# A change to a kernel

A Trainium2 kernel in raw Bass. Each change is traced through the code before it is run; then its result is given, and at the end why.

## The inputs

From the reference program:

~~~python
D_MODEL = 2048
BATCH = 1
SEQ = 256
DEPTH = 1
DEC_BATCH = 8
DEC_SEQ = 4
PAST_LEN = 1024
PAGE_SIZE = 128
HEAD_DIM_A = 128
N_HEADS_A = D_MODEL // 256
C_A = N_HEADS_A * HEAD_DIM_A
IDX_HEADS = 8
IDX_DIM = 64
TOPK_MAX = 256
Q_BLOCK = 32
HEAD_B = 64
N_HEADS_B = D_MODEL // 128
C_B = N_HEADS_B * HEAD_B
D_DECAY = 64
D_AAA = 64
D_GATE = 160
LNX_EPS = 64e-5
D_FF = -(-8 * D_MODEL // (3 * 256)) * 256
ROPE_THETA = 500000.0
ROPE_FRACTION = 4
NORM_EPS = 1e-6
COLS_A = [C_A, C_A, C_A, IDX_HEADS * IDX_DIM, IDX_DIM, IDX_HEADS, D_MODEL, D_MODEL]
COLS_B = [C_B, C_B, C_B, D_DECAY, D_AAA, D_GATE]
N_IN_A = 3 * C_A + IDX_HEADS * IDX_DIM + IDX_DIM + IDX_HEADS + 2 * D_MODEL
N_IN_B = 3 * C_B + D_DECAY + D_AAA + D_GATE
kernel_name = 'hybrid_dsa_rwkv7_decoder_step'
~~~

The reference program's inputs, by name, type and shape:

~~~text
x_prompt: float32 [1, 256, 2048]
x_sample: float32 [8, 4, 2048]
cache_k: float32 [1, 80, 128, 8, 128]
cache_v: float32 [1, 80, 128, 8, 128]
cache_kidx: float32 [1, 80, 128, 64]
state_wkv: float32 [1, 8, 16, 64, 64]
state_shift: float32 [1, 8, 2048]
page_table: int32 [8, 8]
g_mix: float32 [1, 2048]
w_in: float32 [1, 2048, 11112]
mu_b: float32 [1, 3360]
w0: float32 [1, 1024]
w2: float32 [1, 64, 1024]
a0: float32 [1, 1024]
a2: float32 [1, 64, 1024]
g2: float32 [1, 160, 1024]
k_k: float32 [1, 1024]
k_a: float32 [1, 1024]
r_k: float32 [1, 16, 64]
lnx_w: float32 [1, 1024]
lnx_b: float32 [1, 1024]
w_pa: float32 [1, 1024, 2048]
w_pb: float32 [1, 1024, 2048]
w_o: float32 [1, 2048, 2048]
g_ffn: float32 [1, 2048]
w_gate: float32 [1, 2048, 5632]
w_up: float32 [1, 2048, 5632]
w_down: float32 [1, 5632, 2048]
g_final: float32 [2048]
~~~

## The kernel

This version passes the check below. Parts that the changes do not touch are left out, as marked.

~~~python
from contextlib import ExitStack
import numpy as np
import concourse.bass as bass
from concourse import mybir
F32 = mybir.dt.float32
I32 = mybir.dt.int32
ALU = mybir.AluOpType
ACT = mybir.ActivationFunctionType
AX = mybir.AxisListType
P = 128
DM, SEQ, NB, NS, PAST, PAGE = 2048, 256, 8, 4, 1024, 128
NSAMP = NB * NS
NT = SEQ + NSAMP
NX = NT + NB
KT = DM // P
HA, DH = 8, 128
IH, IDIM = 8, 64
HB, DB = 16, 64
CT = HB * DB // P
# ... lines 20 to 79 left out
    b, tt = np.arange(NSAMP) // NS, np.arange(NSAMP) % NS
# ... lines 81 to 89 left out
def program(nc, wst, wdn, xT, cst_d, prm_d, lora_d, kT_d, v_d, ki_d, wkv_d, pt_d, o_y, o_k, o_v, o_ki, o_wkv,
            o_shift, o_wkvs):
    with ExitStack() as ctx:
        def sb(name, shape, dt=F32):
            return ctx.enter_context(nc.sbuf_tensor(name, shape, dt))
        sems = {}
        def sem(name):
            if name not in sems:
                sems[name] = ctx.enter_context(nc.semaphore(name))
            return sems[name]
# ... lines 100 to 102 left out
        ar = sb("arena", [P, 35520])
# ... lines 104 to 108 left out
        def p_(name, j, n=1):
            at, w = PRM[name]
            return prm[:, at + j:at + j + n]
        def area(at, *shape):
            n = int(np.prod(shape))
            v = ar[:, at:at + n]
            if len(shape) == 2:
                v = v.rearrange("p (a b) -> p a b", b=shape[1])
            if len(shape) == 3:
                v = v.rearrange("p (a b c) -> p a b c", b=shape[1], c=shape[2])
            return v
        R, K, VP = area(0, CT, NT), area(2304, CT, NT), area(4608, CT, CH + NT)
        V = VP[:, :, CH:]
        AA, DEC, KK, BV = area(7168, CT, NT), area(9472, CT, NT), area(11776, CT, NT), area(14080, CT, NT)
# ... lines 123 to 127 left out
        YT = area(33216, CT, NT)
# ... lines 129 to 148 left out
        def sml(*shape):
            n = int(np.prod(shape))
            v = small[:, sm_at[0]:sm_at[0] + n]
            sm_at[0] += n
            if len(shape) == 2:
                v = v.rearrange("p (a b) -> p a b", b=shape[1])
            if len(shape) == 3:
                v = v.rearrange("p (a b c) -> p a b c", b=shape[1], c=shape[2])
# ... lines 157 to 159 left out
        ps = [ctx.enter_context(nc.psum_tensor(f"ps{i}", [P, 512], F32)) for i in range(8)]
        rows_d = nc.dram_tensor("sample_rows", (6, NSAMP, HB * DB), F32)
# ... lines 162 to 165 left out
        yrow_d = nc.dram_tensor("sample_y", (NSAMP, HB * DB), F32)
# ... lines 167 to 172 left out
        GL, TI, TMP = area(18432, CH, CH), area(19456, CH, CH), area(20480, CH, CH)
        SAR, SBK = area(16384, CT, 64), area(16896, CT, 2, 64)
        SGR, STI = area(17920, CT, 64), area(18432, CT, CH)
# ... lines 176 to 184 stand in the diff
        VR = area(2304, 2, HA * DH)
        VS = area(29184, HA * DH)
        G2 = area(9472, 2, 1024)
        YM, YD, Y2 = area(11520, CT, NT), area(13824, CT, NT), area(11520, CT, NT)
# ... lines 189 to 208 left out
        class Chain:
# ... lines 210 to 215 left out
            def enter(self, turn, per):
                self.n0, self.per, self.off = self.n, per, turn * per
            def leave(self, turns):
                assert self.n - self.n0 == self.per, (self.n - self.n0, self.per)
                self.n, self.off = self.n0 + self.per * turns, 0
        def settle(eng):
# ... lines 222 to 227 stand in the diff
            sp.dma_start(cst[:, :], cst_d).then_inc(sem("const_in"), 16)
            sp.dma_start(prm[:, :], prm_d).then_inc(sem("const_in"), 16)
            sp.dma_start(hT[:, :, NT:NX], xT[:, :, NT:NX]).then_inc(sem("const_in"), 16)
            sp.dma_start(ptab[:, :], pt_d).then_inc(sem("const_in"), 16)
            sp.dma_start(LORA, lora_d[0]).then_inc(sem("lora_in"), 16)
            def unit(slot, u):
                sp.dma_start(ring[:, slot].rearrange("p k c -> p (k c)"),
                             wst[bass.ds(u, 1)].rearrange("a p n -> p (a n)")).then_inc(sem(f"w_in{slot}"), 16)
            def down_unit(slot, u):
                sp.dma_start(ring[:, slot].rearrange("p k c -> p (k c)")[:, 0:FQ * P],
                             wdn[bass.ds(u, 1)].rearrange("a p n -> p (a n)")).then_inc(sem(f"w_in{slot}"), 16)
            def units(a, b, load, shift=0):
                turns = (b - a) // 4
                if turns:
                    with sp.Fori(0, turns) as i:
                        for s in range(4):
                            sp.wait_ge(sem("unit_read"), i * 4 + (a + s - 3))
                            load((a + s) % 4, i * 4 + (a + s - shift))
                for u in range(a + 4 * turns, b):
                    sp.wait_ge(sem("unit_read"), u - 3)
# ... lines 248 to 251 left out
            def k_page(b, p):
                page = sp.value_load(ptab[0:1, bass.ds(b * NPG + p, 1)], min_val=0, max_val=POOL - 1)
                sp.dma_start(KP[:, p], kT_d[bass.ds(page, 1)].rearrange("a p n -> p (a n)")).then_inc(
                    sem(f"k_in{p // 4}"), 16)
            def v_page(b, p):
# ... lines 257 to 263 stand in the diff
            sp.wait_ge(sem("wkv_out"), 16)
            for p in range(NPG):
                v_page(0, p)
            with sp.Fori(0, NB - 1) as b:
                sp.wait_ge(sem("ss_done"), b + 1)
                settle(sp)
                for p in range(NPG):
                    k_page(b + 1, p)
                sp.wait_ge(sem("pv_done"), b + 1)
                settle(sp)
# ... lines 274 to 277 left out
            sp.wait_ge(sem("y_done"), 1)
            sp.dma_start(o_y, SQ2).then_inc(sem("y_out"), 16)
            sp.wait_ge(sem("y_out"), 16)
            for name, n in (("shift_out", 1), ("v_out", 1), ("k_out", 1), ("ki_out", 1), ("wkv_out", 1),
                            ("wkvs_out", 2)):
                sp.wait_ge(sem(name), 16 * n)
        @block.tensor
        def _(pe):
            mm, tr = nc.tensor.matmul, nc.tensor.transpose
            ident, ones, blk = c_("ident"), c_("ones"), c_("blk")
# ... lines 288 to 317 left out
            pe.sem_inc(sem("bank_free"), 2)
            pe.sem_inc(sem("chunk_done"), 1)
# ... lines 320 to 333 left out
            for j in range(CT):
# ... lines 335 to 337 left out
                mm(ps[2 + j % 4][:, 0:NT], blk, BV[:, j, :], start=True, stop=True).then_inc(sem("norm"), 1)
# ... lines 339 to 353 left out
                ins.then_inc(sem("rows"), 1)
# ... lines 355 to 412 left out
            def chunk(i, s):
# ... lines 414 to 428 left out
                pe.wait_ge(sem("state"), n + 1)
# ... lines 430 to 466 left out
            pe.wait_ge(sem("state"), NCH + 1)
# ... lines 468 to 473 left out
            ins.then_inc(sem("vrows"), 1)
            pe.wait_ge(sem("vrows_out"), 6)
            def pscore(n):
# ... lines 477 to 479 left out
                mm(ps[2 + n % 2][:, 0:SEQ], Q[:, h, qt * P:(qt + 1) * P], KA[:, h, 0:SEQ],
                   start=True, stop=True).then_inc(sem("ps_done"), 1)
            def pturn(n):
                pe.wait_ge(sem("pp_done"), n + 1)
                if n >= 2:
                    pe.wait_ge(sem("pt_out"), n - 1)
                for k in range(2):
                    ins = tr(ps[4 + n % 2][:, k * P:(k + 1) * P], PP[:, n % 2, k * P:(k + 1) * P], ident)
                ins.then_inc(sem("pt_done"), 1)
            def pvalue(n):
                qt, h = n // HA, n % HA
                pe.wait_ge(sem("pt_out"), n + 1)
                if n >= 2:
                    pe.wait_ge(sem("oa_prompt"), n - 1)
                for k in range(2):
                    ins = mm(ps[6 + n % 2][:, 0:P], VR[:, k, h * P:(h + 1) * P], PT[:, n % 2, k, :],
# ... lines 496 to 539 stand in the diff
                n = i * 4 + s
                pe.wait_ge(sem("qb_done"), n + 1)
                pe.wait_ge(sem("sel_done"), n + 1)
# ... lines 543 to 545 left out
                settle(pe)
                for j in range(4):
                    mm(ps[2][32 * j:32 * j + 32, 0:2 * P + NSAMP], SEL[0:NSAMP, :], MSK[0:NSAMP, j, :],
                       start=True, stop=False, skip_group_check=True)
                for h in range(HA):
                    mm(ps[2][0:32, 2 * P:2 * P + NSAMP], QZH[:, h, :], KA[:, h, SEQ:NT], start=False, stop=(h == HA - 1),
                       skip_group_check=True)
                for h in range(HA):
                    for j in range(4):
                        ins = mm(ps[2][32 * j:32 * j + 32, 0:2 * P], QZH[:, h, :],
# ... lines 556 to 563 left out
                settle(pe)
                for j in range(4):
                    ins = mm(ps[3][32 * j:32 * j + 32, P:P + 1], NMR[0:1, :], ones[0:1, 0:1], start=True, stop=True)
# ... lines 567 to 651 left out
        def _(act):
            fn = nc.scalar.activation
# ... lines 654 to 693 left out
                act.wait_ge(sem("rows"), a + 1)
# ... lines 695 to 706 left out
            act.sem_inc(sem("sidx_relu"), 3)
            with act.Fori(0, NB // 2) as i:
                ch.enter(i, 4)
                for s in range(2):
# ... lines 711 to 715 left out
                    fn(WSB[0:NSAMP, s, :], WS[0:NSAMP, bass.ds(i * 2 * NS + s * NS, NS)], ACT.Copy).then_inc(
                        sem("qs_done"), 1)
                    act.wait_ge(sem("sidx"), b + 1)
                    for half in range(2):
                        fn(RL[0:NSAMP, half * 512:(half + 1) * 512], ps[2 + half][0:NSAMP, :], ACT.Relu).then_inc(
                            sem("sidx_relu"), 1)
                    fn(RL[0:NSAMP, PAST:PAST + NS], ps[4][0:NSAMP, 0:NS], ACT.Relu).then_inc(sem("sidx_relu"), 1)
# ... lines 723 to 729 left out
            with act.Fori(0, 6) as i:
                for s in range(4):
                    act.wait_ge(sem("unit_read"), i * 4 + (U_QKV + s + 1))
                    fn(qkv[:, bass.ds(i * 4 + s, 1), :].rearrange("p a n -> p (a n)"), ps[(U_QKV + s) % 2][:, 0:NT],
                       ACT.Copy).then_inc(sem("bank_free"), 1)
# ... lines 735 to 740 left out
            def stage_b(c):
# ... lines 742 to 744 left out
                for a in range(2):
                    fn(SV[:, :, a, :], VP[:, :, bass.ds(c * CH, 2 * CH)], ACT.Copy).then_inc(sem("sv_done"), 1)
            def stage_inverse(c):
                for a in range(2):
                    act.dma_start(STI[64 * a:64 * a + CH].rearrange("p a b -> p (a b)"),
                                  inv_d[bass.ds(c, 1), a].rearrange("a s j t -> s (a j t)")).then_inc(
                        sem("sti_in"), 16)
            def stage_a(c):
                act.dma_start(SAR.rearrange("p a b -> p (a b)"),
                              arbk_d[0][bass.ds(c, 1)].rearrange("a p n -> p (a n)")).then_inc(sem("sar_in"), 16)
                act.dma_start(SGR.rearrange("p a b -> p (a b)"),
                              gram_d[bass.ds(c, 1)].rearrange("a p n -> p (a n)")).then_inc(sem("sgr_in"), 16)
            def chunk(i, s):
                n = i * 4 + s
                act.wait_ge(sem("turned"), n + 1)
                for q in range(4):
                    a, half = q % 2, q // 2
                    fn(UV[64 * a + CH:64 * a + 64, half * 4:half * 4 + 4, :],
                       ps[2 + half][64 * a + CH:64 * a + 64, :].rearrange("p (j a c) -> p j a c", a=2, c=64)[:, :, a, :],
                       ACT.Copy).then_inc(sem("turned_out"), 1)
# ... lines 765 to 767 left out
                fn(XS[0:CH], ps[2][0:CH, :].rearrange("p (h i) -> p h i", i=64), ACT.Copy).then_inc(sem("x_out"), 1)
                act.wait_ge(sem("u_done"), n + 1)
                fn(UV[0:CH], ps[4][0:CH, :].rearrange("p (h i) -> p h i", i=64), ACT.Copy).then_inc(sem("u_out"), 1)
                stage_inverse(nxt)
                act.wait_ge(sem("chunk_done"), n + 2)
                fn(YT[:, :, bass.ds(i * 4 * CH + s * CH, CH)],
                   ps[6][:, 0:CT * CH].rearrange("p (j t) -> p j t", t=CH), ACT.Copy).then_inc(
# ... lines 775 to 777 left out
                fn(GA[:, bass.ds(n, 1), :].rearrange("p a n -> p (a n)"), ps[(U_GA + s) % 2][:, 0:NT],
                   ACT.Copy).then_inc(sem("bank_free"), 1)
            act.sem_inc(sem("y_out_of_bank"), 1)
            stage_b(0)
            stage_inverse(0)
            stage_a(0)
            with act.Fori(0, 2) as i:
# ... lines 785 to 790 stand in the diff
                        sem("vrows_out"), 1)
            act.wait_ge(sem("v_out"), 16)
# ... lines 793 to 808 stand in the diff
                    fn(PT[:, m % 2, :, :], ps[4 + m % 2][:, 0:2 * P].rearrange("p (k q) -> p k q", q=P),
                       ACT.Copy).then_inc(sem("pt_out"), 1)
            def sequence(i, s):
# ... lines 812 to 817 left out
                fn(QZD, Q[:, :, bass.ds(nxt, NS)], ACT.Copy, scale=SCALE).then_inc(sem("qb_done"), 1)
                act.wait_ge(sem("nmx_done"), n + 1)
                fn(ER, ps[2][:, 0:2 * P + NSAMP], ACT.Exp, bias=NMX, accum_out=SUMC).then_inc(sem("ex_done"), 1)
                act.wait_ge(sem("unit_read"), n + (U_GA + 9))
                fn(GA[:, bass.ds(n + 8, 1), :].rearrange("p a n -> p (a n)"), ps[(U_GA + s) % 2][:, 0:NT],
                   ACT.Copy).then_inc(sem("bank_free"), 1)
                slot = (U_GA + 12 + s) % 4
                act.dma_start(ring[:, slot].rearrange("p k c -> p (k c)"),
                              wst[bass.ds(i * 4 + (U_GA + 12 + s), 1)].rearrange("a p n -> p (a n)")).then_inc(
                    sem(f"w_in{slot}"), 16)
                act.wait_ge(sem("pv_done"), n + 1)
                fn(OR[:, 512:], ps[6][:, :], ACT.Copy).then_inc(sem("or_done"), 1)
            act.wait_ge(sem("oa_prompt"), 2 * HA)
            act.wait_ge(sem("qz_zero"), 1)
            act.sem_inc(sem("ex_done"), 1)
            QZD = QZ.rearrange("p (h x) -> p h x", x=36)[:, :, 0:NS]
            fn(QZD, Q[:, :, SEQ:SEQ + NS], ACT.Copy, scale=SCALE).then_inc(sem("qb_done"), 1)
# ... lines 835 to 838 left out
            with act.Fori(0, KT // 2) as i:
                for s in range(2):
# ... lines 841 to 844 left out
                    fn(SGB[:, s, :], ps[3 * s][:, 0:NT], ACT.Sigmoid).then_inc(sem("gates"), 1)
# ... lines 846 to 848 left out
            fn(RSTD, RSTD, ACT.Sqrt).then_inc(sem("root"), 1)
            act.wait_ge(sem("h_done"), 2)
            with act.Fori(0, FT // 2) as i:
                for t in range(2):
                    act.wait_ge(sem("ff_free"), i * 2 + (t + 1))
                    act.wait_ge(sem("unit_read"), i * 4 + (U_FF + 2 * t + 1))
                    fn(SIL[:, t, :], ps[2 * t][:, 0:NT], ACT.Silu).then_inc(sem("silu"), 1)
# ... lines 856 to 858 left out
            fn(RSTD, RSTD, ACT.Sqrt).then_inc(sem("root"), 1)
        @block.vector
        def _(dve):
            tt, ts, stt, cp, red = (nc.vector.tensor_tensor, nc.vector.tensor_scalar, nc.vector.scalar_tensor_tensor,
                                    nc.vector.tensor_copy, nc.vector.tensor_reduce)
            ch = Chain(dve, "dve_chain")
            def inv_rms(n):
                dve.wait_ge(sem("squares_summed"), n + 1)
                ts(RSTD, ps[7][:, 0:NT], 1.0 / DM, EPS, ALU.mult, ALU.add).then_inc(sem("mean_sq"), 1)
# ... lines 868 to 879 left out
            cp(LAST[:, :, 1:], hT[:, :, SEQ:NT].rearrange("p k (b t) -> p k b t", t=NS)[:, :, :, NS - 1]).then_inc(
                sem("h_done"), 1)
            def mix(u, par, dst, rows=P):
# ... lines 883 to 887 left out
                stt(dst, DIF[0:rows], mu[0:rows], bank[0:rows], ALU.mult, ALU.add).then_inc(sem("bank_free"), 1)
# ... lines 889 to 904 left out
            full = [P, CT, NT]
# ... lines 906 to 942 left out
            for j in range(CT):
                dve.wait_ge(sem("bonus"), j + 1)
                tt(AA[:, j, :], V[:, j, :], ps[2 + j % 4][:, 0:NT], ALU.mult).then_inc(sem("bonus_out"), 1)
            for j in range(5):
# ... lines 947 to 950 left out
                tt(x, ROPI[:, 0, :], ROPI[:, 1, :], ALU.add).then_inc(sem("rope_idx_out"), 1)
# ... lines 952 to 964 left out
            for n in range(2 * IH):
# ... lines 966 to 970 left out
                stt(acc, RL2[:, n % 2, :], WR[:, qt, h:h + 1],
                    c_("negtri")[:, qt * SEQ:(qt + 1) * SEQ] if h == 0 else acc, ALU.mult, ALU.add).then_inc(
                    sem("pidx_sum"), 1)
            dve.wait_ge(sem("pidx_sum"), 2 * IH)
            dve.sem_inc(sem("sc_out"), 1)
            def scores_out(b):
# ... lines 977 to 979 left out
                tt(SC4[0:NS, PAST:], ps[7][0:NS, 0:NS], c_("negblk")[0:NS, 0:NS], ALU.add).then_inc(sem("sc_out"), 1)
# ... lines 981 to 996 left out
            with dve.Fori(0, TOPK_P // 8) as i:
                ch.enter(i, 4)
                for qt in range(2):
                    settle(dve)
                    ch(nc.vector.max(out=M8[:, qt, :], in_=SCP[:, qt, :]))
                    settle(dve)
                    ch(nc.vector.match_replace(out=SCP[:, qt, :], in_to_replace=M8[:, qt, :], in_values=SCP[:, qt, :],
                                               imm_value=TAKEN))
            ch.leave(TOPK_P // 8)
            ch(ts(MP, SCP, -2e38, NEG, ALU.is_gt, ALU.mult))
            ch(tt(MP, MP, c_("negtri").rearrange("p (a n) -> p a n", n=SEQ), ALU.add))
            dve.wait_ge(sem("scs_in"), 16)
            scs = SCS[0:NSAMP]
            with dve.Fori(0, TOPK_S // 8) as i:
                ch.enter(i, 2)
                settle(dve)
                ch(nc.vector.max(out=M8[0:NSAMP, 2, :], in_=scs))
                settle(dve)
                ch(nc.vector.match_replace(out=scs, in_to_replace=M8[0:NSAMP, 2, :], in_values=scs, imm_value=TAKEN))
            ch.leave(TOPK_S // 8)
            ch(ts(scs, scs, -2e38, NEG, ALU.is_gt, ALU.mult))
            ch(nc.vector.memset(MSK0[0:NSAMP], NEG))
            ch(cp(MSK0[0:NSAMP, :, 0:2 * P], scs[:, 0:PAST].rearrange("p (j n) -> p j n", n=2 * P)))
# ... lines 1020 to 1025 stand in the diff
                for s in range(2):
                    dve.wait_ge(sem("rope"), i * 2 + (s + 1))
                    dve.wait_ge(sem("rope_out"), i * 2 + (s + 2))
                    x = flat(QK[:, bass.ds(i * 2 + s, 1), :])
                    ch(tt(ROPT[:, 0, :], ps[6 + s][:, 0:NT], c_("sinA"), ALU.mult))
                    ch(tt(ROPT[:, 1, :], x, c_("cosA"), ALU.mult))
                    tt(x, ROPT[:, 0, :], ROPT[:, 1, :], ALU.add).then_inc(sem("rope_out"), 1)
# ... lines 1033 to 1038 stand in the diff
                for q in range(4):
                    a, half = q % 2, q // 2
                    cp(BR[64 * a:64 * a + 64, half * 4:half * 4 + 4, :],
# ... lines 1042 to 1044 left out
                cp(XS[64:64 + CH], ps[2][64:64 + CH, :].rearrange("p (h c) -> p h c", c=64)).then_inc(sem("x_out"), 1)
                dve.wait_ge(sem("u_done"), n + 1)
                cp(UV[64:64 + CH], ps[4][64:64 + CH, :].rearrange("p (h c) -> p h c", c=64)).then_inc(sem("u_out"), 1)
                dve.wait_ge(sem("chunk_done"), n + 2)
# ... lines 1049 to 1102 stand in the diff
                    red(ROWMAX[:, n % 2, :], PS_[:, n % 2, :], AX.X, ALU.max, negate=True).then_inc(sem("nmax"), 1)
                if 1 <= n <= 2 * HA:
                    m = n - 1
                    dve.wait_ge(sem("pexp"), m + 1)
                    ch(nc.vector.reciprocal(ROWSUM[:, m % 2, :], ROWSUM[:, m % 2, :]))
                    if m >= 2:
# ... lines 1109 to 1116 stand in the diff
            dve.sem_inc(sem("oa_out"), 1)
            def select(b):
                tt(SEL[0:NSAMP], c_("dmask")[0:NSAMP], c_("oneseq")[0:NSAMP, bass.ds(b, 1)].broadcast_to(
                    [NSAMP, NSAMP]), ALU.mult).then_inc(sem("sel_done"), 1)
            select(0)
            with dve.Fori(0, NB) as b:
                ch.enter(b, 2)
                dve.wait_ge(sem("ss_done"), b + 1)
                red(MXC, ps[2][:, 0:2 * P + NSAMP], AX.X, ALU.max).then_inc(sem("mx_done"), 1)
                select(b + 1)
                dve.wait_ge(sem("mxT"), b + 1)
                red(NMR[0:1], ps[3][0:1, 0:P].rearrange("p (j n) -> p n j", n=NSAMP), AX.X, ALU.max,
                    negate=True).then_inc(sem("nm_done"), 1)
                dve.wait_ge(sem("mb"), b + 1)
                cp(NMX, ps[3][:, P:P + 1]).then_inc(sem("nmx_done"), 1)
                dve.wait_ge(sem("et_done"), b + 1)
                ch(cp(PTS[0:NSAMP, 2, 0:NSAMP], ps[4][0:NSAMP, 2 * P:2 * P + NSAMP]))
                cp(PTS[:, 0:2, :], ps[4][:, 0:2 * P].rearrange("p (a n) -> p a n", n=P)).then_inc(sem("pts_done"), 1)
                dve.wait_ge(sem("den"), b + 1)
                ch(nc.vector.reciprocal(RCP, ps[3][:, P + 1:P + 2]))
                tt(PICK, c_("pick"), RCP.broadcast_to([P, NSAMP]), ALU.mult).then_inc(sem("pick_done"), 1)
                dve.wait_ge(sem("pv_done"), b + 1)
                cp(OR[:, 0:512], ps[5][:, :]).then_inc(sem("or_done"), 1)
                dve.wait_ge(sem("os_done"), b + 1)
                cp(OA[:, :, bass.ds(b * NS + SEQ, NS)], ps[7][:, 0:NSAMP].rearrange("p (h t) -> p h t", t=NS)).then_inc(
                    sem("oa_out"), 1)
            ch.leave(NB)
            dve.sem_inc(sem("mix_free"), 2)
            with dve.Fori(0, KT // 2) as i:
                ch.enter(i, 4)
                for s in range(2):
# ... lines 1148 to 1152 left out
                    tt(flat(MIXT[:, bass.ds(n, 1), :]), T1[:, s, :], T2[:, s, :], ALU.add).then_inc(
# ... lines 1154 to 1156 left out
            dve.sem_inc(sem("o_free"), 2)
            with dve.Fori(0, KT // 4) as i:
                for s in range(4):
                    dve.wait_ge(sem("unit_read"), i * 4 + (U_O + s + 1))
                    x = flat(X1[:, bass.ds(i * 4 + s, 1), :])
                    tt(x, x, ps[s % 2][:, 0:NT], ALU.add).then_inc(sem("o_free"), 1)
# ... lines 1163 to 1169 left out
            dve.sem_inc(sem("ff_free"), 2)
# ... lines 1171 to 1176 left out
            dve.sem_inc(sem("down_free"), 2)
            with dve.Fori(0, KT // 2) as i:
                for t in range(2):
                    dve.wait_ge(sem("unit_read"), i * 8 + (U_DOWN + 4 * t + 4))
                    x = flat(X1[:, bass.ds(i * 2 + t, 1), :])
                    tt(x, x, ps[t][:, 0:NT], ALU.add).then_inc(sem("down_free"), 1)
# ... lines 1183 to 1190 left out
        def _(pool):
# ... lines 1192 to 1223 left out
            def store_scores(b):
                pool.wait_ge(sem("sc_out"), b + 2)
                pool.dma_start(sc_d[bass.ds(b * NS, NS), :], SC4[0:NS, :]).then_inc(sem("sc_stored"), 16)
            with pool.Fori(0, NB // 2 - 1) as i:
# ... lines 1228 to 1237 left out
            for b in range(NB):
                for a in range(6):
                    pool.dma_start(SR[b * HB:(b + 1) * HB, a], rows_d[a, b * NS:(b + 1) * NS, :].rearrange(
                        "t (h j) -> h t j", j=DB)).then_inc(sem("sr_in"), 16)
            pool.wait_ge(sem("inv_done"), 1)
            for c in range(NCH):
                for a in range(2):
                    at = c * HB + a * CT
# ... lines 1246 to 1286 stand in the diff
            pool.wait_ge(sem("qb_done"), NB + 1)
            pool.dma_start(XR, xT[:, :, 0:NT]).then_inc(sem("x_again"), 16)
def kernel(**inputs):
# ... lines 1290 to 1293 left out
    def tiles_of(w):
        k, n = w.shape
# ... lines 1296 to 1299 left out
    n_in_a = w_in.shape[1] - 3360
    wa, wb = w_in[:, :n_in_a], w_in[:, n_in_a:]
    def padded(w, n):
        return np.concatenate([w, np.zeros((w.shape[0], n - w.shape[1]), f32)], 1)
# ... lines 1304 to 1337 left out
    for name, shape in outs.items():
# ... lines 1339 to 1352 left out
~~~

## The check

Each version is built for the chip and then run in the instruction-level simulator with its race detector on. The run must end, and the outputs must be finite and agree with the reference within bounds. A version can fail by a data race, a semaphore race, a deadlock, NaN or inf, wrong values, a read of memory that it has not written, or a refusal by the build. The simulator fills memory that was never written with NaN and refuses most reads of bytes that still belong to an earlier tile.

## Change 1, to the kernel above

~~~diff
--- before.py
+++ after.py
@@ -176,9 +176,11 @@
         SV = area(18688, CT, 2, 64)
         UV, XS, BR = area(19712, CT, 64), area(20224, CT, 64), area(20736, CT, 64)
         ST = area(22528, CT, 64)
-        S2, TA, TY = area(9472, 32, 64), area(11520, 32, 64), area(13568, 32, 64)
+        RP, RD = 48, 16
+        S2, TA = area(9472, RP, DB), area(12544, RP, DB)
+        S3, TB = area(2304, RD, DB), area(3328, RD, DB)
         SR = area(31488, 6, NS, 64)
-        SY, SA = area(15616, NS, 64), area(15872, 32)
+        SY, SA, SB = area(15616, NS, 64), area(15872, RP), area(15936, RD)
         YR = area(22528 + 512, HB * DB)
         GA = area(0, KT, NT)
         OA = area(4608, HA, NT)
@@ -222,6 +224,20 @@
             eng.sem_inc(sem("settled"), 1)
         def bc(a, shape):
             return a.unsqueeze(len(a.shape)).broadcast_to(shape)
+        def recurrence(tt, ch, t, state, tmp, sums, r0, n, total):
+            shape = [P, n, DB]
+            def row(a):
+                return SR[:, a, bass.ds(t, 1), :].broadcast_to(shape)
+            ch(tt(tmp, state, row(4), ALU.mult))
+            total(tmp, sums.unsqueeze(2))
+            ch(tt(state, state, row(1), ALU.mult))
+            ch(tt(tmp, sums.unsqueeze(2).broadcast_to(shape), row(5), ALU.mult))
+            ch(tt(state, state, tmp, ALU.subtract))
+            ch(tt(tmp, SR[:, 3, bass.ds(t, 1), r0:r0 + n].rearrange("p a n -> p n a").broadcast_to(shape), row(2),
+                  ALU.mult))
+            ch(tt(state, state, tmp, ALU.add))
+            ch(tt(tmp, state, row(0), ALU.mult))
+            total(tmp, SY[:, bass.ds(t, 1), r0:r0 + n].rearrange("p a n -> p n a"))
         @block.sync
         def _(sp):
             sp.dma_start(XT, xT[:, :, 0:NT]).then_inc(sem("x_in"), 16)
@@ -257,7 +273,7 @@
                 page = sp.value_load(ptab[0:1, bass.ds(b * NPG + p, 1)], min_val=0, max_val=POOL - 1)
                 sp.dma_start(VG[:, p], v_d[bass.ds(page, 1)].rearrange("a p n -> p (a n)")).then_inc(
                     sem(f"v_in{p // 4}"), 16)
-            sp.wait_ge(sem("ob_done"), 1)
+            sp.wait_ge(sem("ob_done"), CT // 2)
             for p in range(NPG):
                 k_page(0, p)
             sp.wait_ge(sem("oa_prompt"), 2 * HA)
@@ -496,44 +512,45 @@
                              start=(k == 0), stop=(k == 1))
                 ins.then_inc(sem("pv_prompt"), 1)
             def y_turn(n):
-                if n == 6:
+                if n == 0:
                     pe.wait_ge(sem("yrow_in"), 16)
                     pe.wait_ge(sem("bank_free"), U_GA + 10)
                     for j in range(CT):
                         ins = tr(ps[1][:, j * NSAMP:(j + 1) * NSAMP], YR[0:NSAMP, j * P:(j + 1) * P],
                                  ident[0:NSAMP, 0:NSAMP])
                     ins.then_inc(sem("yT"), 1)
-                for j in range(4 * (n - 7), 4 * (n - 6)):
-                    if n in (7, 8):
+                for q in range(4):
+                    out = ps[q % 2][:, 0:NT]
+                    if n in (1, 2):
+                        j = 4 * (n - 1) + q
                         pe.wait_ge(sem("yT_out"), 1)
                         if j >= 2:
                             pe.wait_ge(sem("mean_out"), j - 1)
-                        mm(ps[j % 2][:, 0:NT], blk, YT[:, j, :], start=True, stop=True).then_inc(sem("mean"), 1)
-                for j in range(4 * (n - 9), 4 * (n - 8)):
-                    if n in (9, 10):
+                        mm(out, blk, YT[:, j, :], start=True, stop=True).then_inc(sem("mean"), 1)
+                    if n in (3, 4):
+                        j = 4 * (n - 3) + q
                         pe.wait_ge(sem("g2_in"), 32)
                         pe.wait_ge(sem("mean_out"), min(CT, 7 + j))
                         if j >= 2:
                             pe.wait_ge(sem("gate_out"), j - 1)
-                        out = ps[j % 2][:, 0:NT]
                         mm(out, G2[:, 0, j * P:(j + 1) * P], SG[:, 0, :], start=True, stop=False)
                         mm(out, G2[0:32, 1, j * P:(j + 1) * P], SG[0:32, 1, :], start=False, stop=True).then_inc(
                             sem("gate"), 1)
-                for j in range(4 * (n - 11), 4 * (n - 10)):
-                    if n in (11, 12):
+                    if n in (5, 6):
+                        j = 4 * (n - 5) + q
                         pe.wait_ge(sem("y_sq"), 1)
                         pe.wait_ge(sem("gate_out"), min(CT, 7 + j))
                         if j >= 2:
                             pe.wait_ge(sem("var_out"), j - 1)
-                        mm(ps[j % 2][:, 0:NT], blk, Y2[:, j, :], start=True, stop=True).then_inc(sem("var"), 1)
-            for n in range(2 * HA + 2):
+                        mm(out, blk, Y2[:, j, :], start=True, stop=True).then_inc(sem("var"), 1)
+            for n in range(2 * HA + 3):
                 y_turn(n)
                 if n < 2 * HA:
                     pscore(n)
-                if 1 <= n <= 2 * HA:
-                    pturn(n - 1)
-                if n >= 2:
-                    pvalue(n - 2)
+                if 2 <= n <= 2 * HA + 1:
+                    pturn(n - 2)
+                if n >= 3:
+                    pvalue(n - 3)
             pe.wait_ge(sem("oa_prompt"), 2 * HA)
             pe.wait_ge(sem("var_out"), CT)
             def sequence(i, s):
@@ -785,6 +802,7 @@
                 for s in range(4):
                     chunk(i, s)
             act.wait_ge(sem("vrows"), 1)
+            act.wait_ge(sem("wkvs_out"), 32)
             for t in range(2):
                 for half in range(2):
                     fn(VR[:, t, half * 512:(half + 1) * 512], ps[2 + 2 * t + half][:, :], ACT.Copy).then_inc(
@@ -793,16 +811,23 @@
             for half in range(2):
                 fn(VS[0:NSAMP, half * 512:(half + 1) * 512], ps[6 + half][0:NSAMP, :], ACT.Copy).then_inc(
                     sem("vrows_out"), 1)
-            for n in range(2 * HA + 1):
-                if n == 13:
+            for n in range(2 * HA + 2):
+                if n == 3:
+                    act.wait_ge(sem("mean_out"), CT)
+                    fn(Y2, YD, ACT.Square).then_inc(sem("y_sq"), 1)
+                for j in range(4 * (n - 3), 4 * (n - 2)):
+                    if n in (3, 4):
+                        act.wait_ge(sem("gate"), j + 1)
+                        fn(YT[:, j, :], ps[j % 2][:, 0:NT], ACT.Copy).then_inc(sem("gate_out"), 1)
+                if n == 7:
                     act.wait_ge(sem("var_out"), CT)
                     fn(Y2, Y2, ACT.Sqrt).then_inc(sem("var_root"), 1)
                 if n < 2 * HA:
                     act.wait_ge(sem("nmax"), n + 1)
                     fn(PS_[:, n % 2, :], PS_[:, n % 2, :], ACT.Exp, bias=ROWMAX[:, n % 2, :],
                        accum_out=ROWSUM[:, n % 2, :]).then_inc(sem("pexp"), 1)
-                if n >= 1:
-                    m = n - 1
+                if n >= 2:
+                    m = n - 2
                     act.wait_ge(sem("pt_done"), m + 1)
                     if m >= 2:
                         act.wait_ge(sem("pv_prompt"), m - 1)
@@ -1020,6 +1045,13 @@
             tt(MSK0[0:NSAMP, 0, 2 * P:].rearrange("p (b t) -> p b t", t=NS),
                scs[:, PAST:].unsqueeze(1).broadcast_to([NSAMP, NB, NS]),
                c_("negblk")[0:NSAMP, NS:].rearrange("p (b t) -> p b t", t=NS), ALU.add).then_inc(sem("mask_done"), 1)
+            def reduced(x, out):
+                ch(red(out, x, AX.X, ALU.add))
+            dve.wait_ge(sem("s3_in"), 16)
+            with dve.Fori(0, 2) as t:
+                ch.enter(t, 9)
+                recurrence(tt, ch, t, S3, TB, SB, RP, RD, reduced)
+            ch.leave(2)
             dve.sem_inc(sem("rope_out"), 2)
             with dve.Fori(0, HA) as i:
                 ch.enter(i, 4)
@@ -1033,6 +1065,7 @@
             ch.leave(HA)
             dve.wait_ge(sem("rope_out"), 2 + 2 * HA)
             nc.vector.memset(ST, 0.0).then_inc(sem("state"), 1)
+            ch(tt(AA, AA, bc(p_("lnx_b", 0, CT), full), ALU.add))
             def chunk(i, s):
                 n = i * 4 + s
                 dve.wait_ge(sem("turned"), n + 1)
@@ -1049,54 +1082,54 @@
                 ch(tt(ST, ST, ps[7][:, :].rearrange("p (j n) -> p j n", n=64), ALU.add))
                 tt(ST, ST, PC[:, :, bass.ds(n, 1)].broadcast_to([P, CT, 64]), ALU.mult).then_inc(sem("state"), 1)
             with dve.Fori(0, 2) as i:
-                ch.enter(i, 4)
+                ch.enter(i, 4 + 9)
                 for s in range(4):
                     chunk(i, s)
+                    if s == 1:
+                        recurrence(tt, ch, i + 2, S3, TB, SB, RP, RD, reduced)
+                        dve.sem_inc(sem("s3_done"), 1)
             ch.leave(2)
             for name, n in (("sbk_in", 32), ("sti_in", 32), ("sar_in", 16), ("sgr_in", 16)):
                 dve.wait_ge(sem(name), n * (NCH + 1))
             dve.wait_ge(sem("sv_done"), 2 * (NCH + 1))
             def y_turn(n):
-                if n == 6:
+                if n == 0:
                     dve.wait_ge(sem("yT"), 1)
                     cp(YT[:, :, SEQ:NT], ps[1][:, 0:CT * NSAMP].rearrange("p (j n) -> p j n", n=NSAMP)).then_inc(
                         sem("yT_out"), 1)
-                for j in range(4 * (n - 7), 4 * (n - 6)):
-                    if n in (7, 8):
+                for j in range(4 * (n - 1), 4 * n):
+                    if n in (1, 2):
                         dve.wait_ge(sem("mean"), j + 1)
                         stt(YD[:, j, :], ps[j % 2][:, 0:NT], -1.0 / DB, YT[:, j, :], ALU.mult, ALU.add).then_inc(
                             sem("mean_out"), 1)
-                if n == 9:
-                    dve.wait_ge(sem("mean_out"), CT)
-                    tt(Y2, YD, YD, ALU.mult).then_inc(sem("y_sq"), 1)
-                for j in range(4 * (n - 9), 4 * (n - 8)):
-                    if n in (9, 10):
-                        dve.wait_ge(sem("gate"), j + 1)
-                        cp(YT[:, j, :], ps[j % 2][:, 0:NT]).then_inc(sem("gate_out"), 1)
-                for j in range(4 * (n - 11), 4 * (n - 10)):
-                    if n in (11, 12):
+                if n == 4:
+                    dve.wait_ge(sem("y_sq"), 1)
+                    ch(tt(YD, YD, bc(p_("lnx_w", 0, CT), full), ALU.mult))
+                for j in range(4 * (n - 5), 4 * (n - 4)):
+                    if n in (5, 6):
                         dve.wait_ge(sem("var"), j + 1)
                         ts(Y2[:, j, :], ps[j % 2][:, 0:NT], 1.0 / DB, LNX_EPS, ALU.mult, ALU.add).then_inc(
                             sem("var_out"), 1)
-                for j in range(2 * (n - 13), 2 * (n - 12)):
-                    if 13 <= n <= 16:
+                for j in range(n - 8, n - 7):
+                    if 0 <= j < CT:
                         dve.wait_ge(sem("var_root"), 1)
                         ch(nc.vector.reciprocal(Y2[:, j, :], Y2[:, j, :]))
-                if n == 17:
-                    ch(tt(YD, YD, Y2, ALU.mult))
-                    ch(tt(YD, YD, bc(p_("lnx_w", 0, CT), full), ALU.mult))
-                    ch(tt(YD, YD, bc(p_("lnx_b", 0, CT), full), ALU.add))
-                    ch(tt(YD, YD, AA, ALU.add))
-                    tt(YT, YD, YT, ALU.mult).then_inc(sem("ob_done"), 1)
+                        if j % 2 == 1:
+                            pair = slice(j - 1, j + 1)
+                            ch(tt(YD[:, pair], YD[:, pair], Y2[:, pair], ALU.mult))
+                            ch(tt(YD[:, pair], YD[:, pair], AA[:, pair], ALU.add))
+                            tt(YT[:, pair], YD[:, pair], YT[:, pair], ALU.mult).then_inc(sem("ob_done"), 1)
             dve.wait_ge(sem("v_out"), 16)
             dve.wait_ge(sem("vrows"), 1)
             ch(cp(MSK[0:NSAMP], MSK0[0:NSAMP]))
-            for n in range(2 * HA + 2):
+            for n in range(2 * HA + 3):
                 y_turn(n)
-                if n == 9:
+                if n == 3:
                     nc.vector.memset(QZ, 0.0).then_inc(sem("qz_zero"), 1)
                 if n < 2 * HA:
                     dve.wait_ge(sem("ps_done"), n + 1)
+                    if n >= 2:
+                        dve.wait_ge(sem("pp_done"), n - 1)
                     stt(PS_[:, n % 2, :], ps[2 + n % 2][:, 0:SEQ], SCALE, MP[:, n // HA, :], ALU.mult,
                         ALU.add).then_inc(sem("ps_out"), 1)
                     dve.wait_ge(sem("ps_out"), n + 1)
@@ -1109,8 +1142,8 @@
                         dve.wait_ge(sem("pt_done"), m - 1)
                     ts(PP[:, m % 2, :], PS_[:, m % 2, :], ROWSUM[:, m % 2, :], None, ALU.mult).then_inc(
                         sem("pp_done"), 1)
-                if n >= 2:
-                    m = n - 2
+                if n >= 3:
+                    m = n - 3
                     dve.wait_ge(sem("pv_prompt"), m + 1)
                     cp(OA[:, m % HA, (m // HA) * P:(m // HA + 1) * P], ps[6 + m % 2][:, 0:P]).then_inc(
                         sem("oa_prompt"), 1)
@@ -1246,41 +1279,31 @@
                     pool.dma_start(inv_d[c, a].rearrange("s j t -> j s t"), TI[at:at + CT]).then_inc(
                         sem("inv_stored"), 16)
             pool.wait_ge(sem("sr_in"), 16 * 6 * NB)
-            def rows(a, s):
-                return SR[:, a, s, :].unsqueeze(1).broadcast_to([P, 32, 64])
-            def halve(t, out):
-                w = 32
+            def halve(x, out):
+                w = DB // 2
                 while w > 1:
-                    ch(tt(t[:, :, 0:w], t[:, :, 0:w], t[:, :, w:2 * w], ALU.add))
+                    ch(tt(x[:, :, 0:w], x[:, :, 0:w], x[:, :, w:2 * w], ALU.add))
                     w //= 2
-                ch(tt(out.unsqueeze(2), t[:, :, 0:1], t[:, :, 1:2], ALU.add))
-            with pool.Fori(0, 2) as i:
-                ch.enter(i, NS * 19)
-                pool.dma_start(S2, wkv_d[:, bass.ds(i * 32, 32), :]).then_inc(sem("s2_in"), 16)
-                pool.wait_ge(sem("s2_in"), i * 16 + 16)
-                for s in range(NS):
-                    ch(tt(TA, S2, rows(4, s), ALU.mult))
-                    halve(TA, SA)
-                    ch(tt(S2, S2, rows(1, s), ALU.mult))
-                    ch(tt(TA, SA.unsqueeze(2).broadcast_to([P, 32, 64]), rows(5, s), ALU.mult))
-                    ch(tt(S2, S2, TA, ALU.subtract))
-                    ch(tt(TA, SR[:, 3, s, bass.ds(i * 32, 32)].unsqueeze(2).broadcast_to([P, 32, 64]), rows(2, s),
-                          ALU.mult))
-                    ch(tt(S2, S2, TA, ALU.add))
-                    ch(tt(TY, S2, rows(0, s), ALU.mult))
-                    halve(TY, SY[:, s, bass.ds(i * 32, 32)])
-                settle(pool)
-                pool.dma_start(o_wkvs[:, bass.ds(i * 32, 32), :], S2).then_inc(sem("wkvs_out"), 16)
-                pool.wait_ge(sem("wkvs_out"), i * 16 + 16)
-            ch.leave(2)
+                ch(tt(out, x[:, :, 0:1], x[:, :, 1:2], ALU.add))
+            pool.dma_start(S3, wkv_d[:, RP:, :]).then_inc(sem("s3_in"), 16)
+            pool.dma_start(S2, wkv_d[:, 0:RP, :]).then_inc(sem("s2_in"), 16)
+            pool.wait_ge(sem("s2_in"), 16)
+            with pool.Fori(0, NS) as t:
+                ch.enter(t, 19)
+                recurrence(tt, ch, t, S2, TA, SA, 0, RP, halve)
+            ch.leave(NS)
+            pool.dma_start(o_wkvs[:, 0:RP, :], S2).then_inc(sem("wkvs_out"), 16)
+            pool.wait_ge(sem("wkvs_out"), 16)
+            pool.dma_start(G2[:, 0, :], lora_d[1]).then_inc(sem("g2_in"), 16)
+            pool.dma_start(G2[0:32, 1, :], lora_d[2, 0:32]).then_inc(sem("g2_in"), 16)
+            pool.wait_ge(sem("s3_done"), 2)
+            pool.dma_start(o_wkvs[:, RP:, :], S3).then_inc(sem("wkvs_out"), 16)
             for b in range(NB):
                 pool.dma_start(yrow_d[b * NS:(b + 1) * NS, :].rearrange("t (h j) -> h t j", j=DB),
                                SY[b * HB:(b + 1) * HB]).then_inc(sem("yrow_stored"), 16)
             pool.wait_ge(sem("yrow_stored"), 16 * NB)
             pool.wait_ge(sem("rope_out"), 2 + 2 * HA)
             pool.dma_start(YR[0:NSAMP], yrow_d[:, :]).then_inc(sem("yrow_in"), 16)
-            pool.dma_start(G2[:, 0, :], lora_d[1]).then_inc(sem("g2_in"), 16)
-            pool.dma_start(G2[0:32, 1, :], lora_d[2, 0:32]).then_inc(sem("g2_in"), 16)
             pool.wait_ge(sem("state"), NCH + 1)
             pool.dma_start(o_wkv, ST).then_inc(sem("wkv_out"), 16)
             pool.wait_ge(sem("oa_out"), NB + 1)
~~~

### Trace

1. Hunks in order.
- Areas: S2 becomes 48 rows (9472..12544), TA 12544..15616, S3 2304..3328, TB 3328..4352, SA 15872..15920, SB 15936..15952. TY goes.
- `recurrence` is shared by GpSimd and VectorE. SP waits `ob_done` >= 4.
- PE `y_turn` moves to turns 0..6, pturn lags 2, pvalue lags 3, loop 19 turns.
- ACT: wait `wkvs_out` 32, Square, gate copies, Sqrt at turn 7, PT copy lags 2, 18 turns.
- DVE: two recurrence turns before rope, two inside the chunk loop, AA += lnx_b, new y_turn, QZ memset at turn 3, wait on `pp_done`.
- Pool: one loop of 4 time steps, `s3_in`/`s3_done`, G2 loads earlier.

2. Space. S2 is 48*64 = 3072 words and ends at TA's start. TA ends at 15616, SY's start; SY is 256 words and ends at SA. SB starts 16 words past SA's end. TB ends at 4352, before VP at 4608. All lie inside the existing arena, so no growth.

3. Chain counts. `recurrence` has seven direct `ch` calls: mult, state mult, tmp, subtract, tmp, add, tmp. It calls `total` twice. With `reduced` that is 7 + 2 = 9, matching `ch.enter(t, 9)`. `halve` runs w = 32, 16, 8, 4, 2 and a final add, 6 calls: 7 + 12 = 19, matching. The chunk loop had four calls; one recurrence at s == 1 gives 4 + 9. The asserts hold.

4. Shapes. `row(a)` is [P,1,64] broadcast to [P,n,64]. `SR[:, 3, ds, r0:r0+n]` turned is [P,n,1]; SY's view is [P,n,1], and `sums.unsqueeze(2)` is [P,n,1]. The reduce takes [P,16,64] to [P,16,1] in fp32; the prompt's `red(ROWMAX...)` already keeps a last dimension of 1. All operands are SBUF, so GpSimd and VectorE may take them. DVE covers t = 0, 1 then i + 2 = 2, 3; rows 48..63 match `wkv_d[:, RP:, :]`.

5. Is SR landed before DVE reads it? Pool passes `sr_in` 576 before it issues the S3 load, and DVE waits `s3_in` 16, so both operands are covered.

6. Does a live buffer lie at 2304..4352? K ended at 4608. GA rows 0..7 written in the chunks end at 8*288 = 2304, exactly S3's start. VR takes the same words: ACT first waits `wkvs_out` 32, whose second 16 follows `s3_done` 2, which follows DVE's last chained TB read. K's own last readers before the S3 load are in left-out lines; pool has passed `inv_done` and `sr_in` by then.

7. Pool's removed `settle(pool)` before the S2 store: is the last S2 write complete? Printed pairs such as `ch(ts(MP...))`, `ch(tt(MP, MP...))` depend on each other, so `ch` waits for its instruction. Seven chained calls follow the last write of S2. The Chain body is left out, but that reading closes it. The new store has a static address. `wkvs_out` 16 is waited before G2 (9472..11520) overwrites S2 and before the second store is issued, so the two DMAs never share the count in flight; the Trainium skill's page on DMA warns of exactly such sharing.

8. SY: pool writes columns 0..47, DVE 48..63. The yrow stores follow `s3_done` 2 and pool's own chain. YD (13824..16128) overlaps SY, SA, SB and TA; DVE first writes YD after `mean`, which follows yT, `yrow_in` and `yrow_stored`. Y2 (11520..13824) overlaps S2 and TA; ACT's Square follows `wkvs_out` 32. These overlaps are ordered.

9. Gate and variance on ACT. Square waits `mean_out` 8. DVE scales YD only after `y_sq` 1, so the square sees the unscaled value. YT[:, j] is overwritten after all means were taken. Bank check: gate j=0 waits mean_out 7 (bank 0's last reader is j=6), j=1 waits 8; var j=0 waits gate_out 7, j=1 waits 8. The `min(CT, 7 + j)` terms keep ps[0] and ps[1] apart. DVE's final read of YT needs gate_out 8: var j>=1 already required it and DVE consumed var.

10. Algebra: the old result is (YD*r*w + b + AA)*g; the new is (YD*w*r + (AA+b))*g. AA gets b once. Reciprocals run at turns 8..15 for j = 0..7; odd j closes a pair, so `ob_done` reaches 4 = CT // 2.

11. Deadlock, turn 0: PE waits `yrow_in` and `bank_free` U_GA+10. Pool reaches the YR load after `s3_done`, stored rows and rope_out 18, none of which needs attention. ACT's wait on 32 needs Pool's two stores and, of the chunks, only finished ones. The eight GA copies plus two seeds meet U_GA+10.
Turn 1: PE mean j=2 waits mean_out 1, from DVE turn 1.
Turn 2: ACT needs nmax 3 and pt_done 1; PE pturn(0) needs pp_done 1 from DVE turn 1.
Turn 3: PE gate j=2 waits gate_out 1, issued by ACT before its exp; DVE's pv_prompt 1 comes from pvalue(0), needing pt_out 1 of ACT turn 2.
Turn 5: var j=2 waits var_out 1 from DVE turn 5.
Turn 7: ACT's var_out 8 came at DVE turn 6.
Turn 10: ACT PT copy m=8 waits pv_prompt 7, PE turn 9; DVE m=9 waits pt_done 8, PE turn 9.
Turn 18: pvalue(15) waits pt_out 16 of ACT turn 17 and oa_prompt 14 of DVE turn 16. Nothing cycles.

12. Ring buffers: PS_[n%2] is rewritten after pp_done n-1, PP after pt_done m-1, PT after pv_prompt m-1, ROWSUM through nmax, which follows the pp_done wait. These still hold with the extra lag.

13. `ob_done` now completes at DVE turn 15, two turns earlier than before. Could K pages land on something softmax 15 still uses? KP's address, and those of PS_, PP and MP, are left out. VG alone waits for `oa_prompt` and `wkv_out`, which suggests KP covers only the AA..YD stretch (7168 up), finished by then. This remains unproved. QZ's memset moves with yT, still three turns behind it.

14. DVE waits `s3_in` before raising `rope_out`. Would pool need rope to get there? The printed pool waits on rope_out come only after the recurrence; `inv_done`'s source is left out.

15. Weighing: no printed line yields a fault. The riskiest new access is S3/TB over old K and later VR, closed by `act.wait_ge(sem("wkvs_out"), 32)` on the later side. The earlier KP load and K's hidden readers leave some risk of a data race. The forecast is a pass.

Verdict before the run: it passes the check (chance of passing: 77 in 100).

### Result

The version passed the check.

## Why change 1 passed

A near version failed with a data race:

~~~text
RaceCondition: Single-core race (core 0)
WRITE(arena) without proper synchronization with prior op READ(arena) that updates wkvs_out to 32, but this WRITE only waited on wkvs_out >= 0. The prior op is SDMA packets on SWDGE queue 0 (qPoolDynamic) engines 0,1,2,3,4,5,6,7,8,9,10,11,12,13,14,15 (#174 on engine 0).
Prior Instruction I-6884 :  PL DMACopy wait:S[s3_done]>=1 out=[dt.float32@out_wkvs_set+3072:[[4096, 128], [1, 1024]]] in=[dt.float32@arena_set+2304:[[35520, 128], [1, 1024]]] queue=qPoolDynamic mode=Copy oob_is_err=True cce_op=AluOpType.bypass single_packet=False ant_dge_precooked=False  update:S[wkvs_out]+=16
[cut]
~~~

From that version to this one (the hunks that bear on the fault; 8 others are left out):

~~~diff
--- before.py
+++ after.py
@@ -802,4 +803,5 @@
                     chunk(i, s)
             act.wait_ge(sem("vrows"), 1)
+            act.wait_ge(sem("wkvs_out"), 32)
             for t in range(2):
                 for half in range(2):
@@ -1078,50 +1088,47 @@
                     if s == 1:
                         recurrence(tt, ch, i + 2, S3, TB, SB, RP, RD, reduced)
+                        dve.sem_inc(sem("s3_done"), 1)
             ch.leave(2)
-            dve.sem_inc(sem("s3_done"), 1)
             for name, n in (("sbk_in", 32), ("sti_in", 32), ("sar_in", 16), ("sgr_in", 16)):
                 dve.wait_ge(sem(name), n * (NCH + 1))
             dve.wait_ge(sem("sv_done"), 2 * (NCH + 1))
             def y_turn(n):
-                if n == 6:
+                if n == 0:
                     dve.wait_ge(sem("yT"), 1)
                     cp(YT[:, :, SEQ:NT], ps[1][:, 0:CT * NSAMP].rearrange("p (j n) -> p j n", n=NSAMP)).then_inc(
                         sem("yT_out"), 1)
-                for j in range(4 * (n - 7), 4 * (n - 6)):
-                    if n in (7, 8):
+                for j in range(4 * (n - 1), 4 * n):
+                    if n in (1, 2):
                         dve.wait_ge(sem("mean"), j + 1)
                         stt(YD[:, j, :], ps[j % 2][:, 0:NT], -1.0 / DB, YT[:, j, :], ALU.mult, ALU.add).then_inc(
                             sem("mean_out"), 1)
-                if n == 9:
-                    dve.wait_ge(sem("mean_out"), CT)
-                    tt(Y2, YD, YD, ALU.mult).then_inc(sem("y_sq"), 1)
-                for j in range(4 * (n - 9), 4 * (n - 8)):
-                    if n in (9, 10):
-                        dve.wait_ge(sem("gate"), j + 1)
-                        cp(YT[:, j, :], ps[j % 2][:, 0:NT]).then_inc(sem("gate_out"), 1)
-                for j in range(4 * (n - 11), 4 * (n - 10)):
-                    if n in (11, 12):
+                if n == 4:
+                    dve.wait_ge(sem("y_sq"), 1)
+                    ch(tt(YD, YD, bc(p_("lnx_w", 0, CT), full), ALU.mult))
+                for j in range(4 * (n - 5), 4 * (n - 4)):
+                    if n in (5, 6):
                         dve.wait_ge(sem("var"), j + 1)
                         ts(Y2[:, j, :], ps[j % 2][:, 0:NT], 1.0 / DB, LNX_EPS, ALU.mult, ALU.add).then_inc(
                             sem("var_out"), 1)
-                for j in range(2 * (n - 13), 2 * (n - 12)):
-                    if 13 <= n <= 16:
+                for j in range(n - 8, n - 7):
+                    if 0 <= j < CT:
                         dve.wait_ge(sem("var_root"), 1)
                         ch(nc.vector.reciprocal(Y2[:, j, :], Y2[:, j, :]))
-                if n == 17:
-                    ch(tt(YD, YD, Y2, ALU.mult))
-                    ch(tt(YD, YD, bc(p_("lnx_w", 0, CT), full), ALU.mult))
-                    ch(tt(YD, YD, bc(p_("lnx_b", 0, CT), full), ALU.add))
-                    ch(tt(YD, YD, AA, ALU.add))
-                    tt(YT, YD, YT, ALU.mult).then_inc(sem("ob_done"), 1)
+                        if j % 2 == 1:
+                            pair = slice(j - 1, j + 1)
+                            ch(tt(YD[:, pair], YD[:, pair], Y2[:, pair], ALU.mult))
+                            ch(tt(YD[:, pair], YD[:, pair], AA[:, pair], ALU.add))
+                            tt(YT[:, pair], YD[:, pair], YT[:, pair], ALU.mult).then_inc(sem("ob_done"), 1)
             dve.wait_ge(sem("v_out"), 16)
             dve.wait_ge(sem("vrows"), 1)
             ch(cp(MSK[0:NSAMP], MSK0[0:NSAMP]))
-            for n in range(2 * HA + 2):
+            for n in range(2 * HA + 3):
                 y_turn(n)
-                if n == 9:
+                if n == 3:
                     nc.vector.memset(QZ, 0.0).then_inc(sem("qz_zero"), 1)
                 if n < 2 * HA:
                     dve.wait_ge(sem("ps_done"), n + 1)
+                    if n >= 2:
+                        dve.wait_ge(sem("pp_done"), n - 1)
                     stt(PS_[:, n % 2, :], ps[2 + n % 2][:, 0:SEQ], SCALE, MP[:, n // HA, :], ALU.mult,
                         ALU.add).then_inc(sem("ps_out"), 1)
@@ -1287,7 +1294,9 @@
             ch.leave(NS)
             pool.dma_start(o_wkvs[:, 0:RP, :], S2).then_inc(sem("wkvs_out"), 16)
-            pool.wait_ge(sem("s3_done"), 1)
+            pool.wait_ge(sem("wkvs_out"), 16)
+            pool.dma_start(G2[:, 0, :], lora_d[1]).then_inc(sem("g2_in"), 16)
+            pool.dma_start(G2[0:32, 1, :], lora_d[2, 0:32]).then_inc(sem("g2_in"), 16)
+            pool.wait_ge(sem("s3_done"), 2)
             pool.dma_start(o_wkvs[:, RP:, :], S3).then_inc(sem("wkvs_out"), 16)
-            pool.wait_ge(sem("wkvs_out"), 32)
             for b in range(NB):
                 pool.dma_start(yrow_d[b * NS:(b + 1) * NS, :].rearrange("t (h j) -> h t j", j=DB),
~~~

The easiest place to break is the words from 2304 to 4352. They hold `S3` and `TB`, and later `VR`, which ACT fills from PSUM. The last user of `S3` is a DMA, `pool.dma_start(o_wkvs[:, RP:, :], S3)`, which reads SBUF until its increment arrives. Only `act.wait_ge(sem("wkvs_out"), 32)`, placed before the `VR` copies, orders ACT behind it. The two stores give 16 each, so 32 means that the `S3` store has finished.

The near version lacked ACT's wait. Its pool did wait for 32, but that does not hold ACT, which waited only for `vrows`. The message names I-6884, the read at `arena_set+2304` that takes `wkvs_out` to 32, and a write that "only waited on wkvs_out >= 0". The writer is cut off; likely it is ACT's first `VR` copy. The rule is shown by the message, and the DMA skill page agrees: a DMA's full completion count, once waited for, gives an order; here the engine that depends on it waits for that count itself, or, as in step 8, for a signal that follows such a wait.

The trace in hindsight. The forecast was right. Step 6 decided it: it found `VR` on the words of `S3` and `TB` and quoted ACT's wait for `wkvs_out` 32.

Step 5 is false in "`sr_in` 576": `16 * 6 * NB` with NB = 8 is 768. The order that it claims still holds.

Steps 6 and 7 rest on the left-out Chain body, among them the claim that `s3_done` 2 follows the last chained `TB` read. Steps 6, 13 and 14 also lean on left-out lines: K's last readers, KP's address, and the source of `inv_done`. The pass settles these doubts for the simulator's race detector. On a chip they are not run.

To carry over. When a change puts a DMA-stored buffer on words that another engine later overwrites, check what orders this engine itself behind the store, such as its own wait for the store's full count or for a signal that follows such a wait; a wait on the issuing queue alone does not hold it.
